# A change to a kernel

A Trainium2 kernel in raw Bass. Each change is traced through the code before it is run; then its result is given, and at the end why.

## The inputs

From the reference program:

~~~python
D_MODEL = 1024
BATCH = 1
SEQ = 512
DEPTH = 2
N_GROUPS = 4
GROUP_WIDTH = D_MODEL // N_GROUPS
D_MIX = N_GROUPS * GROUP_WIDTH
HEAD_DIM = 64
CHUNK = 64
EPS = 1e-6
MASK_VALUE = -1e30
MIN_POS = 1e-30
HA = GROUP_WIDTH // HEAD_DIM
DK_A = HEAD_DIM
DV_A = HEAD_DIM
HB = GROUP_WIDTH // HEAD_DIM
DK_B = HEAD_DIM // 2
DV_B = HEAD_DIM
GLA_GATE_RANK = 16
GLA_GATE_NORMALIZER = 16.0
HC = GROUP_WIDTH // HEAD_DIM
MLA_Q_RANK = 256
MLA_KV_RANK = 128
MLA_NOPE = 64
MLA_ROPE = 32
MLA_V = HEAD_DIM
ROPE_THETA = 10000.0
Q_BLOCK = 128
HD = GROUP_WIDTH // HEAD_DIM
DK_D = HEAD_DIM
DV_D = HEAD_DIM
GDN_CONV = 4
D_FF = 2816
FFN_CONV = 3
IN_SPLITS = (
    HA * DK_A, HA * DK_A, HA * DV_A, HA * DV_A,
    HB * DK_B, HB * DK_B, HB * DV_B, GLA_GATE_RANK, HB * DV_B,
    MLA_Q_RANK, MLA_KV_RANK, MLA_ROPE,
    HD * DK_D, HD * DK_D, HD * DV_D, HD, HD, HD * DV_D,
)
D_IN = sum(IN_SPLITS)
N_A_LAYERS = DEPTH // 2
N_B_LAYERS = DEPTH - N_A_LAYERS
MAIN_W = (3 * D_MODEL) // 4
def setup_inputs(seed=0):
    out = dict(first_inputs(seed))
    for name, value in second_inputs(seed + 1).items():
        if name != "x":
            out[name + "_2"] = value
    return out
def setup_inputs(seed=0):
    import zlib
    import numpy as np
    out = dict(_drawn_inputs(seed))
    spreads = {}
    factors = {'mla_q_norm_g': 2.733,
     'mem_2': 2.969,
     'a_norm_2': 8.0,
     'a_q_norm_2': 8.0,
     'a_k_norm_2': 8.0,
     'a_lambda_q1_2': 8.0,
     'a_lambda_k1_2': 6.183,
     'a_lambda_k2_2': 5.481,
     'a_subln_2': 8.0,
     'kv_norm_2': 8.0,
     'b_norm_2': 8.0,
     'mem_norm_2': 8.0,
     'mem_w_kv_2': 2.918,
     'mem_q_norm_2': 8.0,
     'mem_k_norm_2': 8.0}
    for name, (base, spread) in spreads.items():
        noise = np.random.default_rng([zlib.crc32(name.encode()), seed]).standard_normal(out[name].shape)
        drawn = base * np.exp(spread * noise) if base else spread * noise
        out[name] = jnp.asarray(drawn.astype(out[name].dtype))
    for name, factor in factors.items():
        out[name] = (out[name] * factor).astype(out[name].dtype)
    return out
~~~

## The kernel

This version passes the check below. Parts that the changes do not touch are left out, as marked.

~~~python
import numpy as np
import concourse.bass as bass
from concourse import mybir
from contextlib import ExitStack
F32 = mybir.dt.float32
F32R = mybir.dt.float32r
BF16 = mybir.dt.bfloat16
ACT = mybir.ActivationFunctionType
ALU = mybir.AluOpType
AX = mybir.AxisListType
P = 128
S = 512
D = 1024
KD = D // P
TT = S // P
DEPTH = 2
HEAD = 64
# ... lines 18 to 22 left out
MEM = 256
# ... lines 24 to 28 left out
class Plan:
    def __init__(self):
        self.blocks = []
        self.units = []
        self.first = {}
# ... lines 34 to 100 left out
GATE = 8
# ... lines 102 to 251 left out
class Order:
    def __init__(self, eng, sem):
        self.eng, self.sem, self.count = eng, sem, {}
    def __call__(self, ins, sem=None):
        sem = sem or self.sem
        ins.then_inc(sem, 1)
        self.count[sem.num] = self.count.get(sem.num, 0) + 1
# ... lines 259 to 261 left out
        self.count[sem.num] = self.count.get(sem.num, 0) + 1
class Chain:
    def __init__(self, order):
        self.order, self.last = order, None
# ... lines 266 to 269 left out
    def __call__(self, ins, sem=None):
        sem = sem or self.order.sem
        ins.then_inc(sem, 1)
        count = self.order.count
        count[sem.num] = count.get(sem.num, 0) + 1
# ... lines 275 to 279 left out
class Banks:
    def __init__(self, banks, ready, used):
        self.banks, self.ready, self.used = banks, ready, used
        self.filled = self.taken = 0
# ... lines 284 to 295 left out
class Ring:
    def __init__(self, banks, ready, emptied):
        self.banks, self.ready, self.done = banks, ready, emptied
        self.filled = 0
# ... lines 300 to 311 left out
class Chip:
# ... lines 313 to 320 left out
    def __init__(self, nc, ctx):
        self.nc = nc
        self.w_loaded = [ctx.enter_context(nc.semaphore(f"w_loaded{b}")) for b in range(RING)]
        sems = lambda names, s: {n: ctx.enter_context(nc.semaphore(f"{n}_{s}")) for n in names}
        self.flags, self.spare = sems(self.SIGNALS + self.DELTA_SIGNALS, 0), sems(self.SIGNALS, 1)
        bases = {}
        def sb(name, cols):
            tensor = ctx.enter_context(nc.sbuf_tensor(name, [P, cols], F32))
            bases[name] = nc.sbuf_base - 4 * cols
            return tensor
        self.ring = sb("ring", RING * SLOT_BLOCKS * P)
        self.xT = sb("xT", KD * S)
        self.hT = sb("hT", KD * S)
        self.oT = sb("oT", KD * S)
        self.const = sb("const", CONST_COLS)
        self.small = sb("small", max(SMALL_COLS, SMALL2_COLS))
        self.lbt = sb("lbt", 4 * DEPTH)
        self.lbc = sb("lbc", 4)
        self.arena = sb("arena", ARENA * S)
        self.stat = sb("stat", 64)
        self.eye_b, self.causal_b = (ctx.enter_context(nc.sbuf_tensor(n, [P, P], BF16))[:, :] for n in ("eye_b", "causal_b"))
        self.banks = ctx.enter_context(nc.psum_tensor("banks", [P, 8 * 512], F32))
        self.psum = [self.banks[:, 512 * i:512 * (i + 1)] for i in range(8)]
        rounded = lambda name, n: [nc.alloc_sbuf_tensor_at(f"{name}_r{i}", [P, S], F32R, offset=bases[name] + 4 * S * i)[:, :]
                                   for i in range(n)]
        self.hT_r, self.oT_r, self.arena_r = rounded("hT", KD), rounded("oT", KD), rounded("arena", ARENA)
        same = lambda name: nc.alloc_sbuf_tensor_at(f"{name}_r", [P, CONST[name][1]], F32R, offset=bases["const"] + 4 * CONST[name][0])[:, :]
        self.decay_r, self.eye_r, self.upper_r = same("decay"), same("eye"), same("upper")
# ... lines 349 to 352 left out
    def o(self, k):
        return self.oT[:, k * S:(k + 1) * S]
    def t(self, i, n=1):
        return self.arena[:, i * S:(i + n) * S]
# ... lines 357 to 375 left out
    def sem(self, name):
        return self.flags[name]
# ... lines 378 to 385 left out
class Stream:
    def __init__(self, chip, plan, slot_of):
        self.chip, self.plan, self.slot_of = chip, plan, slot_of
        self.free_after = {i + RING: plan.last_unit_of(i) for i in range(plan.slots - RING)}
# ... lines 390 to 427 left out
class Split:
    def __init__(self, chip, stream, u0, u1, tiles, before=0):
        self.chip, self.stream, self.tiles, self.before = chip, stream, tiles, before
        units = stream.plan.units
        b, end = units[u0][1], units[u1 - 1][1] + units[u1 - 1][2]
        self.chunks, self.chunk_of = [], {}
        while b < end:
            n = min(SPLIT_BLOCKS, end - b, SLOT_BLOCKS - b % SLOT_BLOCKS)
            for i in range(n):
                self.chunk_of[b + i] = (len(self.chunks), i)
            self.chunks.append((b, n))
            b += n
        self.used, inner = [], 0
        for b, n in self.chunks:
            last = max(u for u in range(u0, u1) if units[u][1] < b + n)
            if units[last][1] + units[last][2] == b + n:
                self.used.append((last, "dense_ready", before + last - u0 + 1))
            else:
                inner += 1
                self.used.append((last, "part_used", inner))
        self.hi_made = self.lo_made = 0
# ... lines 449 to 454 left out
    def scalar(self, act, u):
        self.scalar_chunks(act, len(list(self.until(0, u))))
    def vector(self, vec, u):
        self.vector_chunks(vec, len(list(self.until(0, u))))
    def scalar_chunks(self, act, count):
        for c in range(self.hi_made, count):
            b, n = self.chunks[c]
            self.stream.arrived(act, b)
            if c >= len(self.tiles):
                _, sem, count = self.used[c - len(self.tiles)]
                act.wait_ge(self.chip.sem(sem), count)
# ... lines 466 to 468 left out
    def vector_chunks(self, vec, count):
        for c in range(self.lo_made, count):
# ... lines 471 to 492 left out
def split_product_steps(chip, pe, split, u, rhs, each=None):
    _, b0, nk = split.stream.plan.units[u]
    bank = chip.dense.fill(pe)
# ... lines 496 to 512 left out
def product_steps(chip, pe, stream, u, rhs, m=P, each=None):
    _, b0, nk = stream.plan.units[u]
    bank = chip.dense.fill(pe)
# ... lines 516 to 528 left out
def dense_evac(chip, act, ops):
    bank = chip.dense.take(act)
    for i, (func, scale, dst, rows) in enumerate(ops):
        ins = act.activation(dst, bank[rows, :], func, scale=scale)
        if i == len(ops) - 1:
            ins.then_inc(chip.sem("dense_used"), 1)
class Meanwhile:
    def __init__(self, chip, stream, u0, u1, evac, rhs):
        self.chip, self.stream, self.u0, self.u1, self.evac, self.rhs = chip, stream, u0, u1, evac, rhs
        self.made = self.emptied = u0
        self.walk = None
    def steps(self, pe):
# ... lines 541 to 545 left out
    def tensor(self, pe, n=99, blocks=None):
        self.walk = self.walk or self.steps(pe)
        if blocks:
            for _ in range(blocks):
                next(self.walk, None)
            return
        goal = min(self.made + n, self.u1)
        while self.made < goal:
            if next(self.walk, None) is None:
                return
    def scalar(self, act, n=99):
        for u in range(self.emptied, min(self.emptied + n, self.u1)):
            dense_evac(self.chip, act, self.evac[u - self.u0])
            self.emptied = u + 1
# ... lines 560 to 565 stand in the diff
    act.activation(sq[i % 2][:, 0:src.shape[1]], src, ACT.Square).then_inc(chip.sem("sq_ready"), 1)
def norm_sum(chip, pe, i, sq, width=S):
    if i and i % KD == 0:
        pe.wait_ge(chip.sem("rstd_ready"), i // KD)
    pe.wait_ge(chip.sem("sq_ready"), i + 1)
    pe.matmul(chip.psum[NORM_BANK][:, 0:width], chip.c("ones"), sq[i % len(sq)][:, 0:width], start=i % KD == 0,
              stop=i % KD == KD - 1).then_inc(chip.sem("sums_ready"), 1)
def norm_rstd(chip, act, order, n, r, count=KD, size=D, width=S):
    act.wait_ge(chip.sem("sums_ready"), (n + 1) * count)
    order(act.activation(r, chip.psum[NORM_BANK][:, 0:width], ACT.Ln, bias=chip.c("eps"), scale=1.0 / size))
    order(act.activation(r, r, ACT.Exp, scale=-0.5), chip.sem("rstd_ready"))
def rstd(chip, act, order, dst, bank, size, done, bias="eps"):
    order(act.activation(dst, bank, ACT.Ln, bias=chip.c(bias)[0:dst.shape[0]], scale=1.0 / size), chip.sem("t_used"))
    order(act.activation(dst, dst, ACT.Exp, scale=-0.5), done)
X_RSTD = 43
MISC, DR, DC, DZ, DZS = 0, 1, 7, 13, 15
# ... lines 582 to 585 left out
def input_stage(chip, stream, l, small_dram):
# ... lines 587 to 592 left out
    evac += [[(ACT.Copy, 1.0, chip.t(DZ + i), ALL), (ACT.Sigmoid, 1.0, chip.t(DZS + i), ALL)] for i in range(2)]
    raw, cv, sq = ([chip.t(b + i) for i in range(n)] for b, n in ((DR, 6), (DC, 6), (DSQ, 4)))
    hi, lo = chip.o_r, lambda k: chip.t_r(DZS + 2 + k)
    split = Split(chip, stream, u0 + 1, u1, pairs_of(chip.t_r, DZS + 2 + KD, 4), before=1)
    with nc.Block() as block:
# ... lines 598 to 602 left out
        def _(act):
# ... lines 604 to 607 left out
            for i, ops in enumerate(evac):
# ... lines 609 to 611 left out
                if 0 <= i - 2 < 6:
                    act.wait_ge(chip.sem("conv_ready"), i - 1)
                    act.activation(raw[i - 2], cv[i - 2], ACT.Sigmoid).then_inc(chip.sem("sig_ready"), 1)
                if 0 <= i - 3 < 4:
                    act.wait_ge(chip.sem("silu_ready"), i - 2)
                    act.activation(sq[i - 3], cv[i - 3], ACT.Square).then_inc(chip.sem("sq_ready"), 1)
        @block.vector
        def _(vec):
# ... lines 620 to 628 left out
            for i in range(1, len(evac)):
                split.vector(vec, u0 + i)
                if 0 <= i - 2 < 6:
                    n = i - 2
                    w = lambda j: chip.s("conv_d", 4 * n + j)
                    vec.wait_ge(chip.sem("dense_used"), i)
                    v(vec.tensor_scalar(cv[n], raw[n], w(3), None, ALU.mult))
                    for j in range(1, 4):
                        v(vec.scalar_tensor_tensor(cv[n][:, j:], raw[n][:, :S - j], w(3 - j), cv[n][:, j:], ALU.mult, ALU.add),
                          chip.sem("conv_ready") if j == 3 else None)
                if 0 <= i - 3 < 6:
                    vec.wait_ge(chip.sem("sig_ready"), i - 2)
# ... lines 641 to 653 left out
def delta_stage(chip, stream):
# ... lines 655 to 670 left out
    sq = [chip.t(DSQ + i) for i in range(4)]
# ... lines 672 to 699 left out
    with nc.Block() as block:
# ... lines 701 to 870 left out
            pe.wait_ge(chip.sem("q_ready"), 2)
# ... lines 872 to 900 left out
            pe.wait_ge(chip.sem("sq_ready"), 2)
# ... lines 902 to 962 left out
                               ACT.Square).then_inc(chip.sem("sq_ready"), 1)
# ... lines 964 to 968 left out
        def _(vec):
            v = Order(vec, chip.sem("vec_step"))
            tt, stt, ts = vec.tensor_tensor, vec.scalar_tensor_tensor, vec.tensor_scalar
# ... lines 972 to 1045 left out
                free(tt(QE[h], q[h], EB[h], ALU.mult), chip.sem("q_ready"))
# ... lines 1047 to 1088 left out
            vec.wait_ge(chip.sem("sq_ready"), 2)
# ... lines 1090 to 1099 left out
def gla_stage(chip, stream, group, names, evac, work):
# ... lines 1101 to 1141 left out
    with nc.Block() as block:
# ... lines 1143 to 1146 left out
        def _(pe):
# ... lines 1148 to 1182 left out
            pe.wait_ge(chip.sem("q_ready"), 1)
# ... lines 1184 to 1248 left out
            for j in range(nj):
                pe.wait_ge(chip.sem("sq_ready"), j + 1)
                pe.matmul(chip.T.fill(pe), chip.c("blk64"), SQ[j], start=True, stop=True).then_inc(chip.sem("t_ready"), 1)
        @block.scalar
        def _(act):
            a = Order(act, chip.sem("act_step"))
            act.preload_act_table_set(EXP_LN)
            if hgrn:
                act.wait_ge(chip.sem("f_ready"), 2)
                act.activation(F1, F1, ACT.Ln).then_inc(chip.sem("ln_ready"), 1)
                act.activation(F2, F2, ACT.Ln, scale=2.0 ** 60).then_inc(chip.sem("ln_ready"), 1)
            else:
                bank = chip.dense.take(act)
                a(act.activation(F1, bank, ACT.Identity, bias=chip.s("gk_b")), chip.sem("dense_used"))
# ... lines 1263 to 1270 left out
            def exponentials(first, half):
                lv = slice(0, 4) if half == 0 else slice(4, 8)
                for quad in range(2):
                    for z in range(2):
                        bank = chip.T.full(act, first + 2 * quad + z)
                        dst = D[:, lv, 4 * CH * quad:4 * CH * (quad + 1)].rearrange("p l (i z c) -> p l i z c", i=2, z=2)[:, :, :, z, :]
                        act.activation(dst, bank.rearrange("p (i l c) -> p l i c", i=2, l=4), ACT.Exp,
                                       scale=1.0 if hgrn else 1.0 / 16.0).then_inc(chip.sem("t_used"), 1)
# ... lines 1279 to 1283 left out
            for j in range(nj):
                bank = chip.G.full(act, OUT + j)
                act.activation(in_pair(SQ, j), by_pair(bank), ACT.Square).then_inc(chip.sem("sq_ready"), 1)
            for j in range(nj):
                act.activation(R[j], chip.T.full(act, NORM + j), ACT.Ln, bias=chip.c("eps"), scale=1.0 / 64.0).then_inc(chip.sem("t_used"), 1)
                act.wait_ge(chip.sem("t_used"), NORM + j + 1)
                act.activation(R[j], R[j], ACT.Exp, scale=-0.5).then_inc(chip.sem("rstd_ready"), 1)
        @block.vector
        def _(vec):
            v = Order(vec, chip.sem("vec_step"))
            tt, stt, ts = vec.tensor_tensor, vec.scalar_tensor_tensor, vec.tensor_scalar
            free, cut = Chain(v), Chain(v)
            if hgrn:
                lb, one_less = chip.lbc[:, group:group + 1], chip.lbc[:, 2 + group:3 + group]
                v(ts(f, f, one_less, lb, ALU.mult, ALU.add))
# ... lines 1299 to 1302 left out
                v(stt(q, q, HEAD ** -0.5, sig_q, ALU.mult, ALU.mult), chip.sem("q_ready"))
                vec.wait_ge(chip.sem("ln_ready"), 2)
                v(tt(F1, F1, F2, ALU.add), chip.sem("lg_ready"))
            else:
                v.tell(chip.sem("q_ready"))
                vec.wait_ge(chip.sem("y_ready"), 1)
                v(stt(F2, F1, -1.0, F1, ALU.mult, ALU.min), chip.sem("soft_ready"))
                for j in range(nj):
                    free(stt(gate[j], gate[j], chip.s(gain), sig_g[j], ALU.mult, ALU.mult))
                vec.wait_ge(chip.sem("ln_ready"), 1)
                v(stt(F1, F1, 0.0, F2, ALU.min, ALU.subtract), chip.sem("lg_ready"))
# ... lines 1314 to 1316 left out
            def select(j, n, slot, l):
# ... lines 1318 to 1321 left out
                if n == 0:
                    cut(tt(dst, bank, mask, ALU.mult), chip.sem("v_used"))
                else:
                    cut(vec.copy_predicated(dst, mask.bitcast(mybir.dt.int32), bank), chip.sem("v_used") if slot else None)
# ... lines 1326 to 1336 left out
            for h in range(nh):
                free(stt(QM[h], q, chip.c(masks)[:, h:h + 1], D[:, QE], ALU.mult, ALU.mult))
# ... lines 1339 to 1346 left out
            for c in range(NCH - 1):
                at = (c // 2) * CH
                v(stt(STATE[:, chunk(c + 1)], STATE[:, chunk(c)], D[:, QE, (c + 1) * CH - 1:(c + 1) * CH],
                      banks[1 - c % 2][:, at:at + CH], ALU.mult, ALU.add), chip.sem("state_ready"))
# ... lines 1351 to 1364 left out
            for j in range(nj):
                vec.wait_ge(chip.sem("sq_ready"), j + 1)
                v(tt(in_pair(OG, j), by_pair(chip.G.full(vec, OUT + j)), in_pair(gate, j), ALU.mult))
            for j in range(nj):
                vec.wait_ge(chip.sem("rstd_ready"), j + 1)
                v(tt(chip.o(out + j), OG[j], R[j], ALU.mult))
    chip.finish()
class Unit:
# ... lines 1373 to 1378 stand in the diff
        self.scores = Banks(banks, chip.sem("s_ready"), chip.sem("p_ready"))
        wide = max(len(u.pairs) for u in units)
        self.prob = [[chip.t(work + wide * i + j) for j in range(wide)] for i in range(4)]
        n = work + 4 * wide
        self.probT = [chip.t(n), chip.t(n + 1)]
        self.end = n + 2
        assert self.end <= ARENA
        self.stat = stat
        self.lag = 2
        self.sub, n = [], 0
        for u in units:
            self.sub.append(n)
            n += len(u.pairs)
# ... lines 1392 to 1394 left out
    def tensor(self, pe, meanwhile=None):
        chip, n = self.chip, len(self.units)
        evacs = []
        for i in range(n + self.lag + 2):
            if meanwhile:
# ... lines 1400 to 1405 stand in the diff
                    ins = pe.matmul(bank[:, 0:u.keys], q, k, start=True, stop=not masked)
                    if not masked:
                        ins.then_inc(chip.sem("s_ready"), 1)
                for bank in banks if masked else ():
                    pe.matmul(bank[:, u.keys - P:u.keys], chip.eye_b, u.mask, start=False, stop=True).then_inc(chip.sem("s_ready"), 1)
            if 0 <= i - self.lag - 1 < n:
                u = self.units[i - self.lag - 1]
                pe.wait_ge(chip.sem("w_ready"), i - self.lag)
                bank = chip.T.fill(pe)
                for b in range(u.keys // P):
                    ins = pe.transpose(bank[:, b * P:(b + 1) * P], self.prob[(i - self.lag - 1) % 4][0][:, b * P:(b + 1) * P], chip.c("ident"))
                ins.then_inc(chip.sem("t_ready"), 1)
                evacs.append(chip.T.filled)
            if 0 <= i - self.lag - 2 < n:
                u = self.units[i - self.lag - 2]
                if u.first:
                    self.obank = chip.O.fill(pe)
                pe.wait_ge(chip.sem("t_used"), evacs[i - self.lag - 2])
                nb = u.keys // P
                for b in range(nb):
                    ins = pe.matmul(self.obank[u.rows, u.cols], u.values(b), self.probT[(i - self.lag - 2) % 2][:, b * P:(b + 1) * P],
                                    start=b == 0, stop=b == nb - 1)
                if u.last:
                    ins.then_inc(chip.sem("o_ready"), 1)
    def scalar(self, act, a, meanwhile=None):
        chip, n = self.chip, len(self.units)
        front, back = Chain(a), Chain(a)
        for i in range(n + self.lag + 2):
            if meanwhile:
                meanwhile.scalar(act, i)
            alternate(self.exponentials(act, front, i) if i < n else iter(()), self.rest_scalar(act, back, i))
        front.turn()
        back.turn()
    def exponentials(self, act, c, i):
        chip, u = self.chip, self.units[i]
        for j in range(len(u.pairs)):
# ... lines 1442 to 1445 left out
            c(act.activation(self.prob[i % 4][j][:, 0:u.keys], bank[:, 0:u.keys], ACT.Exp, bias=self.col("max", s),
                             scale=-1.0 if self.negated else u.scale, accum_out=self.col("sum", s)), chip.sem("p_ready"))
            yield True
    def rest_scalar(self, act, c, i):
        chip, n = self.chip, len(self.units)
# ... lines 1451 to 1460 left out
    def vector(self, vec, v, meanwhile=None):
        n = len(self.units)
        front, back = Chain(v), Chain(v)
        for i in range(n + self.lag):
            if meanwhile:
                meanwhile.vector(vec, i)
            alternate(self.maxima(vec, front, i) if i < n else iter(()), self.weights(vec, back, i - self.lag) if i >= self.lag else iter(()))
        front.turn()
        back.turn()
    def maxima(self, vec, c, i):
        chip, u = self.chip, self.units[i]
        tt, stt, ts = vec.tensor_tensor, vec.scalar_tensor_tensor, vec.tensor_scalar
        for j in range(len(u.pairs)):
# ... lines 1474 to 1481 left out
            if u.mask is not None:
                c.turn()
                c(tt(bank[:, edge], bank[:, edge], u.mask, ALU.add))
# ... lines 1485 to 1489 left out
            c(ts(self.col("max", s), self.col("inv", s), -u.scale, None, ALU.mult), chip.sem("negm_ready"))
            yield True
    def weights(self, vec, c, i):
        chip, u, w = self.chip, self.units[i], self.prob[i % 4]
        tt, stt, ts = vec.tensor_tensor, vec.scalar_tensor_tensor, vec.tensor_scalar
# ... lines 1495 to 1500 left out
        if len(u.pairs) == 2:
# ... lines 1502 to 1509 left out
            c(stt(p, p, self.col("inv", s), p1, ALU.mult, ALU.subtract), chip.sem("w_ready"))
# ... lines 1511 to 1514 left out
def latent_stage(chip, stream):
# ... lines 1516 to 1525 left out
    TMP, STAT = chip.t(27), chip.t(28)[:, 0:64]
    scale = 96 ** -0.5
    units = []
# ... lines 1529 to 1537 left out
    attn = Attention(chip, units, chip.psum[4:6], 29, STAT)
    paced = lambda **does: Later(range(99)).on(**{n: (lambda job, f=f: f()) for n, f in does.items()})
    with nc.Block() as block:
# ... lines 1541 to 1544 left out
        def _(pe):
            for i in range(3):
                if i != 1:
                    bank = chip.T.fill(pe)
                pe.wait_ge(chip.sem("sq_ready"), i + 1)
# ... lines 1550 to 1552 left out
            for h in range(4):
                product(chip, pe, stream, uq + h, lambda k: cq[k], m=96, each=lambda k: pe.wait_ge(chip.sem("q_ready"), k + 1))
            pe.wait_ge(chip.sem("q_ready"), 3)
# ... lines 1556 to 1572 left out
        def _(act):
            a = Order(act, chip.sem("act_step"))
            act.preload_act_table_set(EXP_LN)
            for i, x in enumerate(cq + [ckv]):
                act.activation(SQ[i], x, ACT.Square).then_inc(chip.sem("sq_ready"), 1)
            rstd(chip, act, a, R[0], chip.T.take(act), 256.0, chip.sem("rstd_ready"))
            rstd(chip, act, a, R[1], chip.T.take(act), 128.0, chip.sem("rstd_ready"))
            for h in range(4):
                a(act.activation(QH[h][0:96, :], chip.dense.take(act)[0:96, :], ACT.Copy), chip.sem("dense_used"))
                a.tell(chip.sem("rope_ready"))
            for h in range(4):
                a(act.activation(KH[h][0:64, :], chip.dense.take(act)[0:64, :], ACT.Copy), chip.sem("dense_used"))
# ... lines 1585 to 1589 left out
                a(act.activation(V_TOK[:, 2 * half:2 * half + 2, :, :], bank, ACT.Copy), chip.sem("dense_used"))
# ... lines 1591 to 1596 left out
                pool.wait_ge(chip.sem("dense_used"), 10 + k + 1)
                p(pool.tensor_tensor(chip.h(k), chip.h(k), part, ALU.add))
        @block.vector
        def _(vec):
            v = Order(vec, chip.sem("vec_step"))
            tt, stt = vec.tensor_tensor, vec.scalar_tensor_tensor
# ... lines 1603 to 1614 left out
            vec.wait_ge(chip.sem("dense_used"), 10)
# ... lines 1616 to 1618 left out
def residual(chip, vec, v, src, gain, r, tmp, done=None):
# ... lines 1620 to 1628 left out
def out_stage(chip, stream):
# ... lines 1630 to 1632 left out
    sq, r = [chip.t(50), chip.t(51)], chip.t(52)
# ... lines 1634 to 1650 left out
                act.wait_ge(chip.sem("dense_used"), k + 1)
# ... lines 1652 to 1661 left out
                v(vec.tensor_tensor(chip.h(k), chip.h(k), chip.dense.take(vec), ALU.add), chip.sem("dense_used"))
# ... lines 1663 to 1665 left out
def glu_stage(chip, stream):
# ... lines 1667 to 1674 left out
    sq, r = gate, conv[0]
    with nc.Block() as block:
# ... lines 1677 to 1704 left out
                        act.wait_ge(chip.sem("prod_ready"), j - 1)
                    split.scalar(act, u0 + 2 * j)
                    a(act.activation(gate[j % 2], chip.dense.take(act), ACT.Copy), chip.sem("dense_used"))
                    a.tell(chip.sem("gate_ready"))
                    split.scalar(act, u0 + 2 * j + 1)
                    a(act.activation(up[j % 2], chip.dense.take(act), ACT.Copy), chip.sem("dense_used"))
# ... lines 1711 to 1715 left out
                    act.wait_ge(chip.sem("prod_ready"), j - 1)
# ... lines 1717 to 1722 left out
                act.activation(chip.h(k), bank, ACT.Copy).then_inc(chip.sem("dense_used"), 1)
# ... lines 1724 to 1729 left out
        def _(vec):
            v = Order(vec, chip.sem("vec_step"))
            stt = vec.scalar_tensor_tensor
# ... lines 1733 to 1745 left out
                    vec.wait_ge(chip.sem("gate_ready"), j + 1)
# ... lines 1747 to 1753 left out
                    v(vec.tensor_tensor(chip.t(LO + j - 1), conv[(j - 1) % 2], up[(j - 1) % 2], ALU.mult), chip.sem("prod_ready"))
# ... lines 1755 to 1759 left out
            vec.wait_ge(chip.sem("dense_used"), 2 * NFF + KD)
            residual(chip, vec, v, chip.h, lambda k: chip.s("post_ffn", k), r, None, chip.sem("res_ready"))
    chip.finish(chip.w_loaded)
LQ, LK, LV, LQM, LG8, LSIG, LKM, LVM, LMEM, LCOS, LSIN, LSPLIT = 0, 6, 12, 18, 20, 28, 30, 31, 32, 36, 37, 46
# ... lines 1764 to 1781 left out
def late_project_stage(chip, stream, kind, layer, small_dram, pos_dram, mem_dram, work):
    nc = chip.nc
    chip.start()
    diff = kind == "diff"
# ... lines 1786 to 1801 left out
    sq = [chip.t(work + i // 2)[:, MEM * (i % 2):MEM * (i % 2 + 1)] for i in range(4)]
# ... lines 1803 to 1807 left out
    with nc.Block() as block:
# ... lines 1809 to 1830 left out
                    product(chip, pe, stream, u, mem, each=lambda k: pe.wait_ge(chip.sem("q_ready"), k + 1))
# ... lines 1832 to 1842 left out
        def _(act):
# ... lines 1844 to 1854 left out
            for u in range(u0, u1):
# ... lines 1856 to 1862 left out
                    act.activation(KM[:, int(n[2]), :], bank[:, 0:MEM], ACT.Copy).then_inc(chip.sem("dense_used"), 1)
                elif n == "mv":
                    bank = chip.dense.take(act).rearrange("p (i c) -> p i c", i=2)
                    act.activation(VM, bank, ACT.Copy).then_inc(chip.sem("dense_used"), 1)
                elif n[0] == "v":
                    empty_values(chip, act, VT, n)
                else:
                    base = LQM if n[:2] == "qm" else LQ if n[0] == "q" else LK
                    scale = HEAD ** -0.5 if not diff and n[0] == "q" and n[:2] != "qm" else 1.0
# ... lines 1872 to 1878 left out
                        act.activation(sq[k % 4], mem(k), ACT.Square).then_inc(chip.sem("sq_ready"), 1)
# ... lines 1880 to 1888 left out
        def _(vec):
            v = Order(vec, chip.sem("vec_step"))
            tt, stt, ts = vec.tensor_tensor, vec.scalar_tensor_tensor, vec.tensor_scalar
# ... lines 1892 to 1926 left out
            def normalise(i):
                gain, _ = gains[i // KD]
                free(stt(operands[i][0], chip.x(i % KD), chip.s(gain, i % KD), r, ALU.mult, ALU.mult), chip.sem("h_ready"))
# ... lines 1930 to 1940 left out
            for j, job in enumerate(jobs):
# ... lines 1942 to 1948 left out
                if j == MEM_AT + KD // 2 + 1:
                    vec.wait_ge(chip.sem("rstd_ready"), 1)
                    for k in range(KD):
                        v(stt(mem(k), mem(k), chip.s("mem_norm", KD * layer + k), rm, ALU.mult, ALU.mult), chip.sem("q_ready"))
# ... lines 1953 to 1959 left out
LAMBDA_INIT = 0.8 - 0.6 * float(np.exp(-0.3 * 0))
def token_major_steps(chip, pe, split, u, h):
    b0, _ = split.stream.plan.units[u][1:]
    banks = [chip.dense.fill(pe), chip.dense.fill(pe)]
# ... lines 1964 to 1980 left out
def empty_values(chip, act, VT, name):
    i, half = int(name[1]), name[-1] == "b"
    bank = chip.dense.take(act).rearrange("p (t c) -> p t c", t=2)
    act.activation(VT[:, 2 * half:2 * half + 2, 256 * i:256 * i + 256], bank, ACT.Copy).then_inc(chip.sem("dense_used"), 1)
class Later:
    def __init__(self, jobs):
        self.jobs, self.next = jobs, 0
    def on(self, **does):
        self.does, self.next = does, 0
# ... lines 1990 to 1994 left out
    def tensor(self, pe, i):
        self.walk("tensor", (i + 1) % 2)
    def scalar(self, act, i):
        self.walk("scalar", (i + 1) % 2)
    def vector(self, vec, i):
        self.walk("vector", (i + 1) % 2)
# ... lines 2001 to 2003 left out
def late_prepare_stage(chip, stream, layer, work):
# ... lines 2005 to 2007 left out
    items = [(chip.t(LKM), chip.s("mem_k", layer))] + [(chip.t(LQM + i), chip.s("mem_q", layer)) for i in range(2)]
    sq, r = [chip.t(work), chip.t(work + 1)], [chip.t(work + 2), chip.t(work + 3)]
    sig = [chip.t(LSIG), chip.t(LSIG + 1)]
# ... lines 2011 to 2014 left out
    SIG_AFTER = GATE // 2
    attn = Attention(chip, memory_units(chip, lambda i: chip.t(LMEM + i)), chip.psum[4:6], work + 2, chip.stat)
    later = Later(jobs[n + 1:])
    with nc.Block() as block:
# ... lines 2019 to 2022 left out
        def _(pe):
            def make(job):
                split_product(chip, pe, split, job[0], h)
            for i in range(n + 1):
                if i < n:
                    bank = chip.T.fill(pe)
                    pe.wait_ge(chip.sem("sq_ready"), i + 1)
                    pe.matmul(bank, chip.c("blk64"), sq[i % 2], start=True, stop=True).then_inc(chip.sem("t_ready"), 1)
# ... lines 2031 to 2033 left out
            attn.tensor(pe, later.on(tensor=make))
# ... lines 2035 to 2037 left out
        def _(act):
            a = Order(act, chip.sem("act_step"))
            def empty(job):
                split.scalar(act, job[-1])
                for u in job:
                    dense_evac(chip, act, [(ACT.Copy, 1.0, chip.t(LG8 + u - u0), ALL)])
                    if (u - u0) % SIG_AFTER == SIG_AFTER - 1:
                        act.wait_ge(chip.sem("dense_used"), u - u0 + 1)
                        for j in range(u - u0 - SIG_AFTER + 1, u - u0 + 1):
                            if j >= 2:
                                act.wait_ge(chip.sem("gate_ready"), j - 1)
                            a(act.activation(sig[j % 2], chip.t(LG8 + j), ACT.Sigmoid), chip.sem("sig_ready"))
                        act.preload_act_table_set(EXP_LN)
            act.preload_act_table_set(EXP_LN)
            split.scalar(act, u0 - 1)
            a(act.activation(sq[0], items[0][0], ACT.Square), chip.sem("sq_ready"))
            for i in range(n):
# ... lines 2055 to 2057 left out
                if i + 1 < n:
                    a(act.activation(sq[(i + 1) % 2], items[i + 1][0], ACT.Square), chip.sem("sq_ready"))
# ... lines 2060 to 2063 left out
            attn.scalar(act, a, later.on(scalar=empty))
# ... lines 2065 to 2067 left out
        def _(vec):
            v = Order(vec, chip.sem("vec_step"))
            tt, stt = vec.tensor_tensor, vec.scalar_tensor_tensor
            def follow(job):
                split.vector(vec, job[-1])
                g = job[0] - u0
                if g % SIG_AFTER == SIG_AFTER - 1:
                    for j in range(g - SIG_AFTER + 1, g + 1):
                        vec.wait_ge(chip.sem("sig_ready"), j + 1)
                        v(tt(chip.t(LG8 + j), chip.t(LG8 + j), sig[j % 2], ALU.mult), chip.sem("gate_ready"))
            split.vector(vec, u0 - 1)
            for i in range(n + 1):
                if i < n:
                    x, g = items[i]
                    vec.wait_ge(chip.sem("rstd_ready"), i + 1)
                    v(stt(x, x, g, r[i % 2], ALU.mult, ALU.mult), chip.sem("kn_ready"))
# ... lines 2084 to 2087 left out
            attn.vector(vec, v, later.on(vector=follow))
# ... lines 2089 to 2091 left out
def memory_units(chip, dst):
    KM = chip.t(LKM).rearrange("p (i m) -> p i m", i=2)
    VM = chip.t(LVM).rearrange("p (i c) -> p i c", i=2)
    units = []
    for h in range(4):
        rows = slice(64 * (h % 2), 64 * (h % 2) + 64)
        for t in range(TT):
            pairs = [(chip.t(LQM + h // 2)[rows, t * P:(t + 1) * P], KM[rows, h // 2, :])]
            units.append(Unit(pairs, MEM, (lambda b, h=h: VM[:, b, h * HEAD:(h + 1) * HEAD]), rows,
                              slice(t * P, (t + 1) * P), first=h % 2 == 0 and t == 0, last=h % 2 == 1 and t == TT - 1,
# ... lines 2102 to 2108 stand in the diff
    units = []
    for h in range(6):
        for t in range(TT):
            keys = (t + 1) * P
            pairs = []
            for c in range(2):
                rows = slice(64 * ((h + c) % 2), 64 * ((h + c) % 2) + 64)
# ... lines 2116 to 2127 stand in the diff
        self.does["scalar"](self.made(i - 1))
    def vector(self, vec, i):
        self.does["vector"](self.made(i - 1))
def diff_stage(chip, stream, layer, work):
    nc = chip.nc
    chip.start()
    u0, u1 = stream.units("v0", f"g{GATE - 1}")
# ... lines 2135 to 2137 left out
    items = [(chip.t(LKM), chip.s("mem_k", layer))] + [(chip.t(LQM + i), neg_m) for i in range(2)]
    items += [(chip.t(LQ + i), neg_q) for i in range(6)] + [(chip.t(LK + i), chip.s("k_g")) for i in range(6)]
    sq, r = [chip.t(work), chip.t(work + 1)], [chip.t(work + 2), chip.t(work + 3)]
    TMP = chip.t(work + 4)
    sig = [chip.t(LSIG), chip.t(LSIG + 1)]
    n = len(items)
    h = parts_of_h(chip, "diff", "b")
# ... lines 2145 to 2151 stand in the diff
    ready_chunks = lambda steps: min(len(split.chunks), v_chunks + 4 + steps // 4)
    with nc.Block() as block:
        @block.sync
        def _(sp):
            stream.loads(sp, u0, u1, split)
        @block.tensor
        def _(pe):
# ... lines 2159 to 2161 left out
            def gates():
                for u in range(ug, u1):
                    yield from split_product_steps(chip, pe, split, u, h)
            def run(walk, count):
                for _ in range(count):
                    next(walk, None)
            v_walk, g_walk = values(), gates()
            for i in range(n + 1):
                if i < n:
                    bank = chip.T.fill(pe)
                    pe.wait_ge(chip.sem("sq_ready"), i + 1)
                    pe.matmul(bank, chip.c("blk64"), sq[i % 2], start=True, stop=True).then_inc(chip.sem("t_ready"), 1)
                    run(v_walk, V_STEPS[i])
                if i >= 4:
                    x, _ = items[i - 1]
# ... lines 2177 to 2185 stand in the diff
            def gates(steps):
                split.scalar_chunks(act, ready_chunks(steps))
# ... lines 2188 to 2204 stand in the diff
                rstd(chip, act, a, r[i % 2], chip.T.take(act), 64.0, chip.sem("rstd_ready"))
                if i + 1 < n:
                    a(act.activation(sq[(i + 1) % 2], items[i + 1][0], ACT.Square), chip.sem("sq_ready"))
                split.scalar_chunks(act, v_made[i] // 2 + 4)
                if i % 5 == 4:
# ... lines 2210 to 2216 stand in the diff
            tt, stt, ts = vec.tensor_tensor, vec.scalar_tensor_tensor, vec.tensor_scalar
            def gates(steps):
# ... lines 2219 to 2228 stand in the diff
            split.vector(vec, u0 - 1)
            for i in range(n + 1):
                if i < n:
                    x, g = items[i]
                    vec.wait_ge(chip.sem("rstd_ready"), i + 1)
                    v(stt(x, x, g, r[i % 2], ALU.mult, ALU.mult), chip.sem("kn_ready"))
                    split.vector_chunks(vec, v_made[i] // 2 + 4)
                if i >= 4:
                    x, _ = items[i - 1]
                    bank = chip.V.take(vec)
                    v(tt(TMP, bank, chip.t(LSIN), ALU.mult), chip.sem("v_used"))
# ... lines 2240 to 2246 stand in the diff
SOFT_TOP = 20.0
def stick_stage(chip, work):
    nc = chip.nc
    chip.start()
# ... lines 2251 to 2259 left out
    with nc.Block() as block:
# ... lines 2261 to 2312 left out
        def _(act):
            act.preload_act_table_set(EXP_LN)
# ... lines 2315 to 2338 left out
        def _(vec):
# ... lines 2340 to 2354 left out
            def rest(s):
                l, before = L[s % 3], L[(s - 1) % 3]
                vec.wait_ge(chip.sem("sum_ready"), s + 1)
                if s % 3 == 0:
                    tt(l[:, :, P:2 * P], l[:, :, P:2 * P], l[:, :, 2 * P:3 * P], ALU.add).then_inc(chip.sem("r_ready"), 1)
                else:
                    tt(l[:, :, P:3 * P], l[:, :, P:3 * P], before[:, :, 0:2 * P], ALU.add).then_inc(chip.sem("r_ready"), 1)
# ... lines 2362 to 2371 left out
def late_out_stage(chip, stream, kind, work, out):
    nc = chip.nc
    chip.start()
    diff = kind == "diff"
    u0, u1 = stream.units("out0", f"out{KD - 1}")
    nn = 6 if diff else 0
    sq = [chip.t(i) for i in (LV + 4, LV + 5, LSIG, LSIG + 1, LCOS, LSIN)]
    heads = [chip.t(i) for i in OUT_DIFF] if diff else [chip.h(i) for i in range(6)] + [chip.t(LMEM), chip.t(LMEM + 1)]
# ... lines 2380 to 2383 left out
    with nc.Block() as block:
        @block.sync
        def _(sp):
            stream.loads(sp, u0, u1, split)
            if diff:
# ... lines 2389 to 2395 left out
        def _(pe):
            for h in range(nn):
                pe.wait_ge(chip.sem("sq_ready"), h + 1)
                pe.matmul(chip.T.fill(pe), chip.c("ones"), sq[h], start=True, stop=True).then_inc(chip.sem("t_ready"), 1)
            for u in range(u0, u1):
                split_product(chip, pe, split, u, lambda k: (hi(k), lo(k)),
                              each=(lambda k: pe.wait_ge(chip.sem("x_lo"), k + 1)) if u == u0 else None)
                if diff and u >= u0 + 2:
                    pe.wait_ge(chip.sem("gate_ready"), u - u0 - 1)
                    pe.matmul(chip.psum[NORM_BANK], chip.c("ones"), xsq[(u - u0) % 2], start=u == u0 + 2, stop=False).then_inc(
                        chip.sem("sums_ready"), 1)
            if diff:
                for k in range(KD - 2, KD):
                    pe.wait_ge(chip.sem("gate_ready"), k + 1)
# ... lines 2410 to 2412 left out
        def _(act):
            a = Order(act, chip.sem("act_step"))
            act.preload_act_table_set(EXP_LN)
            for h in range(nn):
                act.activation(sq[h], heads[h], ACT.Square).then_inc(chip.sem("sq_ready"), 1)
            split.scalar(act, u0 - 1)
            for h in range(KD + 1):
# ... lines 2420 to 2423 left out
                if h >= 1:
                    act.wait_ge(chip.sem("prod_ready"), h)
                    hi_part(chip, act, h - 1, chip.o(h - 1), hi(h - 1))
            def square(k):
# ... lines 2428 to 2430 left out
                act.activation(xsq[k % 2], chip.x(k), ACT.Square).then_inc(chip.sem("gate_ready"), 1)
            for k in range(KD):
                split.scalar(act, u0 + k)
                bank = chip.dense.take(act)
                a(act.activation(chip.h(k), bank, ACT.Copy), chip.sem("dense_used"))
                if diff and k >= 1:
                    square(k - 1)
            if diff:
                square(KD - 1)
                act.wait_ge(chip.sem("sums_ready"), KD)
                a(act.activation(chip.t(X_RSTD), chip.psum[NORM_BANK], ACT.Ln, bias=chip.c("eps"), scale=1.0 / D))
                a(act.activation(chip.t(X_RSTD), chip.t(X_RSTD), ACT.Exp, scale=-0.5))
        @block.vector
        def _(vec):
            v = Order(vec, chip.sem("vec_step"))
            tt, stt = vec.tensor_tensor, vec.scalar_tensor_tensor
            for h in range(KD + 1):
                if h < KD:
                    x = heads[h]
# ... lines 2450 to 2456 stand in the diff
                    split.vector(vec, u0 - 1)
                if h >= 1:
                    lo_part(chip, vec, h - 1, chip.o(h - 1), hi(h - 1), lo(h - 1))
            for k in range(KD + 1):
                if k < KD:
                    split.vector(vec, u0 + k)
                if k >= 1:
                    vec.wait_ge(chip.sem("dense_used"), k)
                    v(tt(chip.x(k - 1), chip.x(k - 1), chip.h(k - 1), ALU.add), chip.sem("res_ready"))
    chip.finish(chip.w_loaded)
def late_layer(chip, kind, layer, small_dram, pos_dram, mem_dram, w_dram, first_slot, out=None):
# ... lines 2468 to 2472 left out
    if kind == "diff":
# ... lines 2474 to 2478 left out
def setup_stage(chip, stream, const_dram, x_dram, lb_dram):
# ... lines 2480 to 2482 left out
    sq = [chip.t(1), chip.t(2)]
    table = chip.lbt[:, :].rearrange("p (l s) -> p l s", l=DEPTH)
    with nc.Block() as block:
# ... lines 2486 to 2499 left out
        def _(act):
            a = Order(act, chip.sem("act_step"))
            act.preload_act_table_set(EXP_LN)
            act.wait_ge(chip.sem("ones_in"), 32)
            act.wait_ge(chip.sem("x_in"), 16)
            for k in range(KD):
                if k == KD // 2:
                    act.wait_ge(chip.sem("x2_in"), 16)
                norm_square(chip, act, k, chip.x(k), sq)
# ... lines 2509 to 2514 left out
            a(act.activation(chip.causal_b, chip.c("causal"), ACT.Copy, scale=-1.0))
# ... lines 2516 to 2518 left out
        def _(pe):
            pe.wait_ge(chip.sem("ones_in"), 32)
            for k in range(KD):
                norm_sum(chip, pe, k, sq)
        @block.vector
        def _(vec):
# ... lines 2525 to 2531 left out
            v(tt(SUM, LB[:, 0:2], LB[:, 2:4], ALU.add))
# ... lines 2533 to 2535 left out
            for l in range(DEPTH):
                v(vec.tensor_scalar(table[:, l, 2:4], table[:, l, 0:2], -1.0, 1.0, ALU.mult, ALU.add))
# ... lines 2538 to 2541 left out
        chip = Chip(nc, ctx)
# ... lines 2543 to 2593 left out
~~~

## The check

Each version is built for the chip and then run in the instruction-level simulator with its race detector on. The run must end, and the outputs must be finite and agree with the reference within bounds. A version can fail by a data race, a semaphore race, a deadlock, NaN or inf, wrong values, a read of memory that it has not written, or a refusal by the build. The simulator fills memory that was never written with NaN and refuses most reads of bytes that still belong to an earlier tile. The race detector takes semaphore waits and drains, with what follows from them, as order. Queue order serves between TensorE's matmuls and transposes, except in the row-tile case below; on another engine it does not order a compute instruction's write after an earlier compute instruction's read, whatever the distance. It also counts as data races, when nothing orders them, two engines on one PSUM bank and 32-partition quadrant, reads included; two matmuls from different row tiles of one tiling mode into one bank and quadrant; and two Pool instructions in which different Q7 cores both read or both write the same 16 partitions, the cores being counted from each operand's start partition. A wait on an engine's compute instruction covers its earlier compute instructions. Most reads of SBUF or PSUM bytes last written under another tensor's name are refused, padding included.

## Change 1, to the kernel above

~~~diff
--- before.py
+++ after.py
@@ -560,6 +560,7 @@
 ALL = slice(0, P)
 NORM_BANK = 7
 EXP_LN = "natural_log_exp_and_others"
+EXP_TANH = "exp_and_others"
 def norm_square(chip, act, i, src, sq):
     if i >= 2:
         act.wait_ge(chip.sem("sums_ready"), i - 1)
@@ -1373,6 +1374,7 @@
     def __init__(self, pairs, keys, values, rows, cols, mask=None, first=False, last=False, dst=None, lam=None, scale=1.0):
         self.pairs, self.keys, self.values, self.rows, self.cols = pairs, keys, values, rows, cols
         self.mask, self.first, self.last, self.dst, self.lam, self.scale = mask, first, last, dst, lam, scale
+        self.needs = ()
 class Attention:
     def __init__(self, chip, units, banks, work, stat, negated=False):
         self.chip, self.units, self.negated = chip, units, negated
@@ -1400,6 +1402,8 @@
                 meanwhile.tensor(pe, i)
             if i < n:
                 u = self.units[i]
+                for name, count in u.needs:
+                    pe.wait_ge(chip.sem(name), count)
                 masked = self.negated and u.mask is not None
                 banks = [self.scores.fill(pe) for _ in u.pairs]
                 for bank, (q, k) in zip(banks, u.pairs):
@@ -2102,7 +2106,7 @@
                               dst=dst(h // 2), scale=HEAD ** -0.5))
     return units
 V_STEPS = (2, 1, 2, 1, 2) * 3
-AHEAD = 6
+AHEAD = 4
 OUT_DIFF = (32, 33, 34, 35, 54, 55, 18, 19)
 def diff_units(chip):
     VT = chip.t(LV, 6).rearrange("p (t c) -> p t c", t=TT)
@@ -2116,12 +2120,13 @@
                 pairs.append((chip.t(LQ + 3 * c + h // 2)[rows, t * P:keys], chip.t(LK + 3 * c + h // 2)[rows, 0:keys]))
             units.append(Unit(pairs, keys, (lambda b, h=h: VT[:, b, h * P:(h + 1) * P]), ALL, slice(t * P, keys), mask=chip.causal_b,
                               first=t == 0, last=t == TT - 1, dst=chip.t(OUT_DIFF[h]), lam=chip.stat[:, 42:43]))
-    return units + memory_units(chip, lambda i: chip.t(OUT_DIFF[6 + i]))
+    units[0].needs = (("q_ready", 12), ("dense_used", 6))
+    return memory_units(chip, lambda i: chip.t(OUT_DIFF[6 + i])) + units
 class Pace:
-    def __init__(self, steps, **does):
-        self.steps, self.does = steps, does
+    def __init__(self, steps, over, **does):
+        self.steps, self.over, self.does = steps, over, does
     def made(self, i):
-        return min(self.steps, AHEAD + 2 * (i + 1))
+        return min(self.steps, AHEAD + (self.steps - AHEAD) * (i + 1) // self.over)
     def tensor(self, pe, i):
         self.does["tensor"](self.made(i) - self.made(i - 1))
     def scalar(self, act, i):
@@ -2145,7 +2150,6 @@
     split = Split(chip, stream, u0, u1, pairs_of(chip.t_r, LSPLIT, 4))
     v_chunks = 3 * 4
     v_made = [sum(V_STEPS[:i]) for i in range(n + 2)]
-    HALF = GATE // 2
     chip.T = Banks(chip.psum[2:3], chip.sem("t_ready"), chip.sem("t_used"))
     chip.O = Banks(chip.psum[6:7], chip.sem("o_ready"), chip.sem("o_used"))
     attn = Attention(chip, diff_units(chip), chip.psum[3:6] + chip.psum[7:8], LCOS, chip.stat, negated=True)
@@ -2177,9 +2181,7 @@
                     pe.wait_ge(chip.sem("kn_ready"), i)
                     pe.matmul(chip.V.fill(pe), chip.c("ropep"), x, start=True, stop=True).then_inc(chip.sem("v_ready"), 1)
             run(g_walk, AHEAD)
-            pe.wait_ge(chip.sem("q_ready"), n - 3)
-            pe.wait_ge(chip.sem("dense_used"), 6)
-            attn.tensor(pe, Pace(GATE * KD, tensor=lambda count: run(g_walk, count)))
+            attn.tensor(pe, Pace(GATE * KD, len(attn.units) + 1, tensor=lambda count: run(g_walk, count)))
         @block.scalar
         def _(act):
             a = Order(act, chip.sem("act_step"))
@@ -2188,17 +2190,14 @@
                 for g in range(gates.done, steps // KD):
                     dense_evac(chip, act, [(ACT.Copy, 1.0, chip.t(LG8 + g), ALL)])
                     gates.done = g + 1
-                    if g % HALF == HALF - 1:
-                        act.wait_ge(chip.sem("dense_used"), 6 + g + 1)
-                        for j in range(g - HALF + 1, g + 1):
-                            if j >= 2:
-                                act.wait_ge(chip.sem("gate_ready"), j - 1)
-                            a(act.activation(sig[j % 2], chip.t(LG8 + j), ACT.Sigmoid), chip.sem("sig_ready"))
-                        act.preload_act_table_set(EXP_LN)
+                    act.wait_ge(chip.sem("dense_used"), 6 + g + 1)
+                    if g >= 2:
+                        act.wait_ge(chip.sem("gate_ready"), g - 1)
+                    a(act.activation(sig[g % 2], chip.t(LG8 + g), ACT.Tanh, scale=0.5), chip.sem("sig_ready"))
             gates.done = 0
             act.preload_act_table_set(EXP_LN)
+            a(act.activation(sq[0], items[0][0], ACT.Square), chip.sem("sq_ready"))
             split.scalar(act, u0 - 1)
-            a(act.activation(sq[0], items[0][0], ACT.Square), chip.sem("sq_ready"))
             for i in range(n):
                 if i >= 2:
                     act.wait_ge(chip.sem("kn_ready"), i - 1)
@@ -2210,7 +2209,8 @@
                     for half in ("", "b"):
                         empty_values(chip, act, VT, f"v{i // 5}{half}")
             split.scalar_chunks(act, ready_chunks(0))
-            attn.scalar(act, a, Pace(GATE * KD, scalar=gates))
+            act.preload_act_table_set(EXP_TANH)
+            attn.scalar(act, a, Pace(GATE * KD, len(attn.units) + 1, scalar=gates))
         @block.vector
         def _(vec):
             v = Order(vec, chip.sem("vec_step"))
@@ -2219,10 +2219,8 @@
                 split.vector_chunks(vec, ready_chunks(steps))
                 for g in range(gates.done, steps // KD):
                     gates.done = g + 1
-                    if g % HALF == HALF - 1:
-                        for j in range(g - HALF + 1, g + 1):
-                            vec.wait_ge(chip.sem("sig_ready"), j + 1)
-                            v(tt(chip.t(LG8 + j), chip.t(LG8 + j), sig[j % 2], ALU.mult), chip.sem("gate_ready"))
+                    vec.wait_ge(chip.sem("sig_ready"), g + 1)
+                    v(stt(chip.t(LG8 + g), sig[g % 2], 1.0, chip.t(LG8 + g), ALU.add, ALU.mult), chip.sem("gate_ready"))
             gates.done = 0
             v(ts(neg_q, chip.s("q_g"), -HEAD ** -0.5, None, ALU.mult))
             v(ts(neg_m, chip.s("mem_q", layer), -HEAD ** -0.5, None, ALU.mult))
@@ -2240,7 +2238,7 @@
                     v(tt(x, x, chip.t(LCOS), ALU.mult))
                     v(tt(x, x, TMP, ALU.add), chip.sem("q_ready"))
             split.vector_chunks(vec, ready_chunks(0))
-            attn.vector(vec, v, Pace(GATE * KD, vector=gates))
+            attn.vector(vec, v, Pace(GATE * KD, len(attn.units) + 1, vector=gates))
     chip.finish()
 STICK_PARTS = (((2, 0), (3, 256)), ((1, 0),), ((0, 0),))
 STICK_WIDE = (384, 384, 512)
@@ -2450,7 +2448,9 @@
                     if h < nn:
                         vec.wait_ge(chip.sem("rstd_ready"), h + 1)
                         v(stt(x, x, chip.s("subln"), r[h % 2], ALU.mult, ALU.mult), chip.sem("kn_ready"))
-                        v(stt(chip.o(h), x, 1.0 - LAMBDA_INIT, chip.t(LG8 + h), ALU.mult, ALU.mult), chip.sem("prod_ready"))
+                        v(stt(chip.o(h), x, 0.5 * (1.0 - LAMBDA_INIT), chip.t(LG8 + h), ALU.mult, ALU.mult), chip.sem("prod_ready"))
+                    elif diff:
+                        v(stt(chip.o(h), x, 0.5, chip.t(LG8 + h), ALU.mult, ALU.mult), chip.sem("prod_ready"))
                     else:
                         v(tt(chip.o(h), x, chip.t(LG8 + h), ALU.mult), chip.sem("prod_ready"))
                 if h == 1:
~~~

### Trace

1. Hunks in order.
- `EXP_TANH` is a new name for `exp_and_others`.
- `Unit.needs` is added. `Attention.tensor` waits on it before a unit's score banks are filled.
- `AHEAD` goes from 6 to 4.
- `diff_units` puts the 16 memory units ahead of the 24 differential ones, and the first differential unit carries `q_ready` 12 and `dense_used` 6.
- `Pace` spreads 64 steps over `over` trips.
- PE loses the waits `q_ready >= n - 3` and `dense_used >= 6` before `attn.tensor`.
- ACT replaces batched Sigmoid by one `Tanh` per gate into `sig[g % 2]`, moves the first Square earlier, and preloads the new table set.
- VectorE computes `(sig + 1) * LG8`.
- `late_out_stage` gains 0.5 factors.

2. Arithmetic. tanh(x/2)+1 is 2·sigmoid(x), so LG8 becomes 2·x·sigmoid(x). Heads 0 to 5 take `0.5 * (1.0 - LAMBDA_INIT)`. Heads 6 and 7 enter `elif diff` with 0.5. The stick layer still uses Sigmoid from `late_prepare_stage` and the plain `tt`. The values match.

3. Is Tanh legal with Exp in that set? The Trainium skill's ScalarE page lists tanh in `exp_and_others`, with copy in every set. The last printed Ln use, `rstd`, is before the preload. `late_out_stage` preloads `EXP_LN` again. The body of `rest_scalar` is left out; the printed calls show no need for Ln.

4. Pace. There are 16 + 24 = 40 units, so `over` is 41. made(-1) = 4, matching `run(g_walk, 4)`; made(0) = 4 + 60//41 = 5; made(1) = 6; made(2) = 8; made(20) = 34; made(40) = 64. PE and ACT run i to 43. VectorE runs i to 41 and calls made(40) = 64. All 8 gates are handled on each engine.

5. Do chunks deadlock? The 24 value steps serve 12 chunks and 64 gate steps serve 16, so `steps // 4` fits. ACT's trip 0 asks for 17 chunks; chunk 16 waits for chunk 12's use, which is gate step 4, done by `run(g_walk, AHEAD)`. At the middle, ACT trip 20 uses made(19) = 33 and asks for 24 chunks, the newest waiting on step 32, done by PE in trip 19. At the end, made(40) gives 32, capped by the list. No cycle.

6. Does `sig` get overwritten early? Gate g writes `sig[g % 2]` after `gate_ready >= g - 1`, the increment of gate g-2. Gates 0 and 1 need none, gate 2 needs 1, gate 7 needs 6. Tanh reads LG8 after `dense_used >= 6 + g + 1`, its own evacuation. VectorE waits `sig_ready >= g + 1`, which also follows Tanh's read of LG8, so its in-place write is ordered. Closed by these two waits.

7. Are the memory operands ready without `q_ready`? With n = 1 + 2 + 12 = 15, PE's loop at i = 15 waits `kn_ready >= 15`. That covers LKM and both LQM tiles. VM comes from the preceding stage. For differential units, `needs` asks q_ready 12, the count of ropes for i = 4 to 15, and dense_used 6 covers VT. That part holds.

8. Does attention scratch hit rope tables? The work base is `LCOS` = 36, so `prob[0][0]` is tile 36 and `prob[0][1]` tile 37 = `LSIN`, both read by VectorE's ropes. The first Exp takes `bias=self.col("max", s)`, made by VectorE in `maxima` after the whole rope loop and signalled through `negm_ready`. The wait in `exponentials` is among left-out lines, but the bias operand depends on it. A wait on that later VectorE instruction covers the earlier ropes.

9. Memory outputs go to tiles 18 and 19, which are LQM. The last reader of tile 18 is memory unit 7 and its evacuation follows `o_ready`. For tile 19 it is unit 15. Being earlier in the list does not alter that relation.

10. The removed wait also guarded PSUM. Which banks does the rope use? PE does `pe.matmul(chip.V.fill(pe), chip.c("ropep"), ...)`, and VectorE reads `bank = chip.V.take(vec)` in `v(tt(TMP, bank, chip.t(LSIN), ALU.mult), chip.sem("v_used"))`. The printed stage sets T to bank 2, O to bank 6 and scores to `chip.psum[3:6] + chip.psum[7:8]`. The definition of `chip.V` is left out. Among eight banks, everything except 0, 1, 2 and 6 is now a score bank. The stage narrows T and O, while the other stages that build an `Attention` use `psum[4:6]` for scores. V sharing score banks, as a free pair 4 and 5, is consistent with that layout but not printed.

11. What orders the last rope reads before the first scores? VectorE's trip 14 issues the `kn_ready` 15 increment and then reads V for items[13]. Trip 15 reads V for items[14]. PE's last rope matmul waits `kn_ready >= 15`, which does not cover either read. With two V banks, its own fill covers only the first ten of the twelve reads; with one bank, eleven. So the last read is never awaited by that loop.

12. Could the gate walk supply the order? Steps 1 to 4 use chunk 12, and trips 0 to 2 reach steps 5, 6 and 8, all in chunks 12 and 13. VectorE made chunks through 14 by its trip 14, where 22//2 + 4 = 15, before the rope of that trip. Gate 0's dense fill depends on ACT's value evacuations, whose VectorE wait is `kn_ready` 13. None of these follows the last ropes.

13. Score fills in trips 0, 1, 2 and 3 take banks 3, 4, 5 and 7, first use each, so no `p_ready` count is needed. `units[0..15].needs` is `()`. The first `w_ready` wait stands in trip 3 after that trip's scores. Under V = banks 4 and 5, unit 1 writes bank 4 while VectorE may still read items[13]'s rotation, and unit 2 writes bank 5 against items[14]'s. V on bank 3 or 7 meets the same gap. Formerly `q_ready >= 12` came after every such read, and now only unit 16 has it. The PSUM page of the Trainium skill makes concurrent engine access to one bank and quadrant a collision, and the detector counts it unordered.

14. Would another bank choice save it? If V were on 6, O's first fill comes in trip 4 after `w_ready`, ordered behind the ropes. That is the passing possibility left by the missing definition.

15. Weighing. Gate arithmetic, pacing, scratch tiles and the table all close. The open place is the early memory scores against the last rope reads, where no printed wait replaces `q_ready >= 12`, and most possible V banks overlap the scores. The forecast is a PSUM data race between TensorE and VectorE, with the uncertainty resting on the unprinted `chip.V`.

Verdict before the run: it fails with a data race (chance of passing: 36 in 100).

### Result

The version failed with a data race.

~~~text
PsumBankConflict: PSUM bank conflict (core 0): PE WRITE(banks) and the earlier DVE READ(banks) both use PSUM bank 4, partitions 0-31, and nothing orders them: the earlier instruction is DVE instruction #1489 and engine PE is only synchronized with DVE instructions through #1487.
Prior Instruction I-11012 : DVE TensorTensor wait:S[v_ready_0]>=11 out=[dt.float32@arena_set+21504:[[28672, 128], [1, 512]]] in=[dt.float32@banks_set+2048:[[4096, 128], [1, 512]], dt.float32@arena_set+18944:[[28672, 128], [1, 512]]] op=AluOpType.mult  update:S[v_used_0]++1
Current Instruction I-9585 :  PE Matmult out=[dt.float32@banks_set+2048:[[4096, 128], [1, 256]]] in=[dt.float32@arena_set+15360:[[28672, 64], [1, 256]], dt.float32@arena_set+9344:[[28672, 64], [1, 128]]] start_tensor_calc=True stop_tensor_calc=True tile_size=(64, 128) tile_position=(0, 0)  update:S[s_ready_0]++1
~~~

## Trying a fix

Step 13 found this: `v_ready_0` >= 11 marks DVE #1489 as items[13]'s read of bank 4, while PE knows DVE only through #1487. The first memory unit must wait for all twelve `v_used` increments, covering either V bank without restoring `q_ready` 12.

~~~diff
--- before.py
+++ after.py
@@ -2122,5 +2122,7 @@
                               first=t == 0, last=t == TT - 1, dst=chip.t(OUT_DIFF[h]), lam=chip.stat[:, 42:43]))
     units[0].needs = (("q_ready", 12), ("dense_used", 6))
-    return memory_units(chip, lambda i: chip.t(OUT_DIFF[6 + i])) + units
+    memory = memory_units(chip, lambda i: chip.t(OUT_DIFF[6 + i]))
+    memory[0].needs = (("v_used", 12),)
+    return memory + units
 class Pace:
     def __init__(self, steps, over, **does):
~~~

The rope loop runs its V read for i = 4 to 15, so `v_used` reaches 12 exactly after the last read. VectorE needs nothing from attention before that, and PE has already issued all twelve rope matmuls, so no cycle arises. Every later score follows this wait. The remaining risk is a fault the race hid: memory units now precede differential ones in the partly unprinted stat columns and chunk pacing. Chance of passing: 82 in 100.

The patched version passed the check.

The run confirms that waiting for all twelve `v_used` increments removes the race and uncovers no second fault; the patched version was not run on a chip. The patch cures the fault and keeps the memory units first. It likely orders slightly more than needed: unit 0 writes bank 3, and its scores need no wait unless the twelfth rope used that bank, which the left-out definition of `chip.V` would settle. Unit 1 needs the wait through bank 4, and unit 2 likely needs it through bank 5.

## Why change 1 failed

The deciding rule, in the message and in the Trainium skill's PSUM page, is that two engines must be ordered on one bank and quadrant. Before the change, `pe.wait_ge(chip.sem("q_ready"), n - 3)` stood before every score and protected bank 4. A chip would be harmed if the accesses overlap: the page reports error 1004 and wrong read data. That run was not made.

The trace in hindsight. The forecast was right, by the right cause. Steps 11 and 13 decided it, and both hold. Step 10 rested on the left-out definition of `chip.V`, guessing banks 4 and 5; the message confirms bank 4 for the 11th rope, while bank 5 for the 12th stays likely. Step 14's escape, V on bank 6, is settled against. Step 8 leaned on the left-out lines of `exponentials`; the patched version adds only the `v_used` wait, so its check raised nothing there, nor in pacing, Tanh or `sig` reuse.

To carry over. When units are reordered so that a wait before a whole stage moves to a later unit, list everything that wait covered, including the other engine's last reads of PSUM banks that the stage reuses, besides the operands it was named for.
